# A change to a kernel

A Trainium2 kernel in raw Bass. Each change is traced through the code before it is run; then its result is given, and at the end why.

## The inputs

From the reference program:

~~~python
D_MODEL = 1024
BATCH = 1
SEQ = 256
DEPTH = 1
DEC_BATCH = 8
DEC_SEQ = 4
PAST_LEN = 2048
PAGE_SIZE = 128
HEAD_DIM = 64
D_MIX = D_MODEL
N_HEADS_A = 6
N_HEADS_B = 6
N_GROUPS_C = 4
D_A = N_HEADS_A * HEAD_DIM
D_B = N_HEADS_B * HEAD_DIM
D_C = D_MIX - D_A - D_B
C_GROUP = D_C // N_GROUPS_C
POOL_WINDOWS = (2, 4, 8, 16)
POOL_BUF = max(POOL_WINDOWS) - 1
CONV_A = 3
CONV_B = 31
D_IN = 3 * D_A + 2 * D_B + D_C
IN_SPLITS = (D_A, 2 * D_A, 3 * D_A, 3 * D_A + D_B, 3 * D_A + 2 * D_B)
N_EXPERTS = 64
TOP_K = 8
N_EXPERT_GROUPS = 8
TOPK_GROUPS = 4
D_EXPERT = 256
D_SHARED = 256
ROUTED_SCALE = 2.5
N_MOD = 6
EPS = 1e-6
kernel_name = 'hybrid_conv_pool_moe_adaln_decode_step'
_drawn_inputs = setup_inputs
def setup_inputs(seed: int = 0) -> dict:
    key = jax.random.key(seed)
    ks = iter(jax.random.split(key, 40))
    def nrm(shape, s):
        return jax.random.normal(next(ks), shape, jnp.float32) * s
    L = DEPTH
    return {
        'x_prompt': nrm((BATCH, SEQ, D_MODEL), 1.0),
        'x_sample': nrm((DEC_BATCH, DEC_SEQ, D_MODEL), 1.0),
        'c_prompt': nrm((BATCH, D_MODEL), 1.0),
        'c_sample': nrm((DEC_BATCH, D_MODEL), 1.0),
        'state_conv_a': nrm((L, DEC_BATCH, CONV_A - 1, D_A), 1.0),
        'state_conv_b': nrm((L, DEC_BATCH, CONV_B - 1, D_B), 1.0),
        'state_pool': nrm((L, DEC_BATCH, POOL_BUF, D_C), 1.0),
        'w_ada': nrm((L, D_MODEL, N_MOD * D_MODEL), 0.5 * D_MODEL ** -0.5),
        'b_ada': nrm((L, N_MOD * D_MODEL), 0.02),
        'norm_mix_g': 1.0 + nrm((L, D_MODEL), 0.02),
        'w_in': nrm((L, D_MODEL, D_IN), D_MODEL ** -0.5),
        'conv_a_w': nrm((L, CONV_A, D_A), CONV_A ** -0.5),
        'conv_b_w': nrm((L, CONV_B, D_B), CONV_B ** -0.5),
        'conv_b_bias': nrm((L, D_B), 0.02),
        'ln_b_g': 1.0 + nrm((L, D_B), 0.02),
        'ln_b_b': nrm((L, D_B), 0.02),
        'pool_w': nrm((L, N_GROUPS_C, C_GROUP, C_GROUP), C_GROUP ** -0.5),
        'pool_scale': 1.0 + nrm((L, D_C), 0.1),
        'w_out': nrm((L, D_MIX, D_MODEL), D_MIX ** -0.5),
        'norm_ffn_g': 1.0 + nrm((L, D_MODEL), 0.02),
        'w_router': nrm((L, D_MODEL, N_EXPERTS), D_MODEL ** -0.5),
        'router_bias': nrm((L, N_EXPERTS), 0.01),
        'w_gate': nrm((L, N_EXPERTS, D_MODEL, D_EXPERT), D_MODEL ** -0.5),
        'w_up': nrm((L, N_EXPERTS, D_MODEL, D_EXPERT), D_MODEL ** -0.5),
        'w_down': nrm((L, N_EXPERTS, D_EXPERT, D_MODEL), D_EXPERT ** -0.5),
        'ws_gate': nrm((L, D_MODEL, D_SHARED), D_MODEL ** -0.5),
        'ws_up': nrm((L, D_MODEL, D_SHARED), D_MODEL ** -0.5),
        'ws_down': nrm((L, D_SHARED, D_MODEL), D_SHARED ** -0.5),
        'final_norm_g': 1.0 + nrm((D_MODEL,), 0.02),
    }
def setup_inputs(seed=0):
    import zlib
    import numpy as np
    out = dict(_drawn_inputs(seed))
    spreads = {}
    factors = {'conv_b_bias': 3.368,
     'ln_b_g': 31.863,
     'ln_b_b': 27.723,
     'final_norm_g': 20.378,
     'pool_scale': 5.577,
     'norm_ffn_g': 3.841,
     'router_bias': 2.67}
    for name, (base, spread) in spreads.items():
        noise = np.random.default_rng([zlib.crc32(name.encode()), seed]).standard_normal(out[name].shape)
        drawn = base * np.exp(spread * noise) if base else spread * noise
        out[name] = __import__('jax').numpy.asarray(drawn.astype(out[name].dtype))
    for name, factor in factors.items():
        out[name] = (out[name] * factor).astype(out[name].dtype)
    return out
~~~

## The kernel

This version passes the check below. Parts that the changes do not touch are left out, as marked.

~~~python
from contextlib import ExitStack
import concourse.bass as bass
from concourse import mybir
F32 = mybir.dt.float32
F32R = mybir.dt.float32r
ALU = mybir.AluOpType
ACT = mybir.ActivationFunctionType
AX_X = mybir.AxisListType.X
P = 128
D = 1024
C = D // P
SEQ, NSEQ, STEPS = 256, 8, 4
NS = NSEQ * STEPS
T = SEQ + NS
TT = 96
NT = T // TT
# ... lines 17 to 23 left out
E, F = 64, 256
GROUPS, TOPG = 8, 4
FC = F // P
# ... lines 27 to 29 left out
CAP = 64
MAXQ = E + T * 8 // CAP
NQ = MAXQ + 4
N_SEQ_ALL = NSEQ + 1
class Jobs:
    def __init__(self):
        self.names, self.bank, self.reader = [], {}, {}
    def add(self, name, bank, reader):
        self.names.append(name)
        self.bank[name], self.reader[name] = bank, reader
    def full(self, name):
# ... lines 41 to 44 left out
    def before(self, name):
# ... lines 46 to 98 left out
def layer(nc, x_prompt, x_sample, c_prompt, c_sample, state_a, state_b, state_p, w_ada, b_ada, norm_mix_g,
          w_in, conv_a_w, conv_b_w, conv_b_bias, ln_b_g, ln_b_b, pool_w, pool_scale, w_out, norm_ffn_g,
          w_router, router_bias, w_gate, w_up, w_down, ws_gate, ws_up, ws_down, final_norm_g,
          y_prompt, y_sample, na_p, nb_p, np_p, na_s, nb_s, np_s):
    J = plan_jobs()
    with ExitStack() as ctx:
        ctx.enter_context(nc.allow_non_contiguous_dma(reason="small vectors and state rows"))
        base = (nc.sbuf_base + 63) // 64 * 64
        def at(kb, name, shape, dt=F32):
            size = 4
            for k in shape[1:]:
                size *= k
            assert base + int(kb * 1024) + size <= nc.sbuf_top, name
            return nc.alloc_sbuf_tensor_at(name, shape, dt, offset=base + int(kb * 1024))
        def sem(name):
            return ctx.enter_context(nc.semaphore(name))
        gu_hi = at(0, "gu_hi", [P, 2, C, 2 * F], F32R)
        gu_lo = at(32, "gu_lo", [P, 2, C, 2 * F], F32R)
# ... lines 117 to 123 stand in the diff
        xT = at(161, "xT", [P, C, T])
        h_hi = at(170, "h_hi", [P, C, T], F32R)
        h_lo = at(179, "h_lo", [P, C, T], F32R)
        hid = at(188, "hid", [P, FC, T])
        hid_hi = at(190.25, "hid_hi", [P, FC, T], F32R)
# ... lines 129 to 141 stand in the diff
        w_out_sb = at(113, "w_out_sb", [P, C, D])
        cat = at(152, "cat", [P, C, T])
# ... lines 144 to 162 left out
        ident = at(196.5, "ident", [P, P])
        ones = at(197, "ones", [P, P])
        rstd = at(197.5, "rstd", [P, T])
        smallv = at(198.75, "smallv", [P, 3, C])
# ... lines 167 to 177 stand in the diff
        pw = at(204.5, "pw", [P, CC, P])
        invc = at(205.5, "invc", [P, CC, KP])
        cT = at(205.625, "cT", [P, C, N_SEQ_ALL])
        iota_i = at(206, "iota_i", [P, KP], mybir.dt.int32)
# ... lines 182 to 187 left out
        c_tok = at(88, "c_tok", [N_SEQ_ALL, D])
        c_sil = at(92, "c_sil", [N_SEQ_ALL, D])
        new_rows = at(170, "new_rows", [NS, 6, DA])
        w_rt = at(188, "w_rt", [P, C, E])
        bias_rt = at(190.25, "bias_rt", [TT, E])
        score = at(199, "score", [TT, NT, E])
        sel = at(199.75, "sel", [TT, NT, E])
        biased = at(203.375, "biased", [TT, NT, E])
        rt_a = at(204.125, "rt_a", [TT, NT, E])
        pair = at(204.875, "pair", [TT, NT * GROUPS, GROUPS])
# ... lines 198 to 202 left out
        before = at(207.375, "before", [TT, TT])
        cum = at(203.375, "cum", [P, E])
        tq_a = at(203.625, "tq_a", [P, E])
        tq_b = at(203.875, "tq_b", [P, E])
# ... lines 207 to 213 stand in the diff
        gu_ps = ctx.enter_context(nc.psum_tensor("gu_ps", [P, 4, 512], F32))
        bank4 = ctx.enter_context(nc.psum_tensor("bank4", [P, 512], F32))
        y_ps = ctx.enter_context(nc.psum_tensor("y_ps", [P, 2 * 512], F32))
        bank7 = ctx.enter_context(nc.psum_tensor("bank7", [P, 512], F32))
        bank = [gu_ps[:, i, :] for i in range(4)] + [bank4[:, :], y_ps[:, 0:512], y_ps[:, 512:], bank7[:, :]]
        def tile(name):
            return bank[J.bank[name]]
# ... lines 221 to 231 left out
        pads, pw_z = sem("pads"), sem("pw_z")
# ... lines 233 to 243 left out
        ln_mean, ln_sq_ready = sem("ln_mean"), sem("ln_sq_ready")
        cat_a, cat_b = sem("cat_a"), sem("cat_b")
# ... lines 246 to 259 stand in the diff
        mid_full = sem("mid_full")
        scat_done, gvec_done = sem("scat_done"), sem("gvec_done")
# ... lines 262 to 264 left out
        y_hi_done, y_lo_done = sem("y_hi_done"), sem("y_lo_done")
        down_full = sem("down_full")
# ... lines 267 to 272 stand in the diff
        def load_flag(eng, row, q):
            return eng.value_load(tab[0:1, row, bass.ds(q, 1)], min_val=0, max_val=E - 1)
        block = ctx.enter_context(nc.Block())
        @block.sync
        def _(sp):
            sp.dma_start(c_tok[0:1, :], c_prompt).then_inc(c_in, 16)
            sp.dma_start(c_tok[1:N_SEQ_ALL, :], c_sample).then_inc(c_in, 16)
            xs = x_sample.rearrange("b t d -> (b t) d")
            sp.dma_start(x_tok[:, 0, :], x_prompt[0, 0:TT, :]).then_inc(x_in, 16)
            sp.dma_start(x_tok[:, 1, :], x_prompt[0, TT:2 * TT, :]).then_inc(x_in, 16)
            sp.dma_start(x_tok[0:SEQ - 2 * TT, 2, :], x_prompt[0, 2 * TT:SEQ, :]).then_inc(x_in, 16)
            sp.dma_start(x_tok[SEQ - 2 * TT:TT, 2, :], xs).then_inc(x_in, 16)
            def load_ada(order, group):
                slot = order % 2
                sp.dma_start(ada[slot][:, :, :],
                             w_ada[0, :, group * D:(group + 1) * D].rearrange("(c p) n -> p c n", p=P)
                             ).then_inc(ada_in[slot], 16)
            load_ada(1, 1)
            sp.wait_ge(psum_full, J.full("hist_p"))
            load_ada(0, 0)
            w_in_v = w_in[0].rearrange("(c p) n -> p c n", p=P)
            for i, (a, b) in enumerate(((3 * DA, 3 * DA + 2 * DB), (0, 3 * DA), (3 * DA + 2 * DB, 3 * DA + 2 * DB + DC))):
                sp.dma_start(w_in_sb[:, :, a:b], w_in_v[:, :, a:b]).then_inc(win_in[i], 16)
            sp.wait_ge(psum_full, J.full("mod1"))
            load_ada(1, 2)
            sp.wait_ge(psum_full, J.full("mod0"))
            load_ada(0, 3)
            sp.wait_ge(psum_full, J.full("mod2"))
            load_ada(1, 4)
            sp.wait_ge(psum_full, J.full("mod3"))
            load_ada(0, 5)
            sp.wait_ge(psum_full, J.full("mod4"))
# ... lines 305 to 332 stand in the diff
            sp.dma_start(yp[TT:2 * TT, :], y_tok[:, 1, :]).then_inc(y_out, 16)
            sp.dma_start(yp[2 * TT:SEQ, :], y_tok[0:SEQ - 2 * TT, 2, :]).then_inc(y_out, 16)
            sp.dma_start(ys, y_tok[SEQ - 2 * TT:TT, 2, :]).then_inc(y_out, 16)
            sp.wait_ge(y_out, 64)
            sp.wait_ge(state_out, 16 * (5 + 3 * NSEQ))
        @block.gpsimd
        def _(pool):
            nc.gpsimd.memset(ident[:, :], 0.0).then_inc(ident_z, 1)
            nc.gpsimd.memset(ones[:, :], 1.0).then_inc(consts, 1)
            pool.wait_ge(ident_z, 1)
            nc.gpsimd.affine_select(out=ident[:, :], in_=ident[:, :], compare_op=ALU.not_equal, fill=1.0, base=0,
                                    pattern=[[-1, P]], channel_multiplier=1).then_inc(consts, 1)
            nc.gpsimd.memset(fold[:, :], 0.0).then_inc(ident_z, 1)
            nc.gpsimd.memset(before[:, :], 1.0).then_inc(ident_z, 1)
            pool.wait_ge(ident_z, 3)
            for i in range(2):
                nc.gpsimd.affine_select(out=fold[:, :], in_=fold[:, :], compare_op=ALU.not_equal, fill=1.0,
                                        base=-i * CAP, pattern=[[-1, CAP]], channel_multiplier=1).then_inc(ident_z, 1)
# ... lines 351 to 357 stand in the diff
            nc.gpsimd.memset(pc[:, :, 0:SP], 0.0).then_inc(pads, 1)
            nc.gpsimd.memset(pw[:, :, :], 0.0).then_inc(pw_z, 1)
            nc.gpsimd.iota(iota_i[:, :], pattern=[[1, KP]], base=1, channel_multiplier=0).then_inc(pads, 1)
            nc.gpsimd.memset(lower[:, :, :], 1.0).then_inc(lowmask, 1)
            pool.wait_ge(lowmask, 1)
            nc.gpsimd.affine_select(out=lower[:, :, :], in_=lower[:, :, :], compare_op=ALU.is_ge, fill=0.0, base=-1,
                                    pattern=[[1, GROUPS], [-1, GROUPS]], channel_multiplier=0).then_inc(lowmask, 1)
            for i, v in enumerate((norm_mix_g[0], norm_ffn_g[0], final_norm_g)):
# ... lines 366 to 380 left out
            pool.wait_ge(pads, 6)
# ... lines 382 to 403 left out
            for buf, first, chunks, start, hist in ((ua, 0, CA, WA, SA), (ub, CA, CB, WB, SB), (pc, CA + CB, CC, WP, SP)):
                nc.gpsimd.tensor_copy(steps[:, first:first + chunks, :].rearrange("p m (b l) -> p m b l", b=NSEQ),
# ... lines 406 to 416 left out
            pool.wait_ge(psum_full, J.full("ln_var"))
            pool.dma_start(w_rt[:, :, :], w_router[0].rearrange("(c p) n -> p c n", p=P)).then_inc(router_in, 16)
            pool.dma_start(bias_rt[:, :], router_bias.broadcast_to([TT, E])).then_inc(router_in, 16)
            def gu_low2(n, slot):
# ... lines 421 to 444 stand in the diff
        def modulate_prompt(act, h, i, shift):
            act.wait_ge(xn_ready[i], 1)
# ... lines 447 to 450 left out
        def _(act):
            act.dma_start(rows[0:KB, :], conv_b_w[0]).then_inc(rows_in, 16)
            act.dma_start(rows[KB:KB + KA, :], conv_a_w[0]).then_inc(rows_in, 16)
            for i, v in enumerate((conv_b_bias, ln_b_g, ln_b_b)):
# ... lines 455 to 464 left out
            def ready(name):
                act.wait_ge(psum_full, J.full(name))
                return tile(name)
            for c in range(C):
                nc.scalar.activation(xT[:, c, :], ready(f"x{c}")[:, 0:T], ACT.Copy).then_inc(act_read, 1)
# ... lines 470 to 476 left out
            for m in range(CA):
                nc.scalar.activation(cat[:, CA + m, :], ready(f"xa{m}")[:, 0:T], ACT.Copy).then_inc(act_read, 1)
                ps = ready(f"ca{m}")
                nc.scalar.activation(ua[:, m, SA:WA], ps[:, 0:SEQ], ACT.Copy)
                nc.scalar.activation(ua[:, m, WA:].rearrange("p (b l) -> p b l", b=NSEQ)[:, :, SA:],
                                     ps[:, SEQ:T].rearrange("p (b l) -> p b l", b=NSEQ), ACT.Copy).then_inc(act_read, 1)
                nc.scalar.activation(ba[:, m, :], ready(f"ba{m}")[:, 0:T], ACT.Copy).then_inc(act_read, 1)
            for m in range(CC):
                ps = ready(f"pc{m}")
                nc.scalar.activation(pc[:, m, SP:WP], ps[:, 0:SEQ], ACT.Copy)
                nc.scalar.activation(pc[:, m, WP:].rearrange("p (b l) -> p b l", b=NSEQ)[:, :, SP:],
                                     ps[:, SEQ:T].rearrange("p (b l) -> p b l", b=NSEQ), ACT.Copy).then_inc(act_read, 1)
            for i, (name, rows_n, cols) in enumerate((("new_a_prompt", SA, DA), ("new_a_sample", NS, DA),
                                                      ("new_b_prompt", SB, DB), ("new_b_sample", NS, DB),
                                                      ("new_p_prompt", SP, DC), ("new_p_sample", NS, DC))):
                nc.scalar.activation(new_rows[0:rows_n, i, 0:cols], ready(name)[0:rows_n, 0:cols],
                                     ACT.Copy).then_inc(act_read, 1)
            act.wait_ge(dve_read, J.read("ln_var"))
            nc.scalar.activation(rstd[:, :], rstd[:, :], ACT.Sqrt).then_inc(ln_rt, 1)
            act.wait_ge(lnn, 1)
            act.wait_ge(ua_done, 2 * CA)
# ... lines 498 to 504 stand in the diff
            act.wait_ge(h_sample[1], 1)
            act.wait_ge(h_prompt[1], C)
            act.wait_ge(state_out, 16 * (5 + 3 * NSEQ))
            nc.scalar.activation(h_hi[:, :, :], hT[:, :, :], ACT.Copy).then_inc(h_hi_ready, 1)
            ps = ready("router")
            nc.scalar.activation(score[:, :, :], ps[0:TT, 0:NT * E].rearrange("p (a e) -> p a e", a=NT),
                                 ACT.Sigmoid).then_inc(act_read, 1)
# ... lines 512 to 532 stand in the diff
                    act.wait_ge(y_full, q)
                    act.wait_ge(gvec_done, q)
                    nc.scalar.activation(y_hi[:, :], y_ps[:, :], ACT.Copy, scale=gvec[:, 1 - s:2 - s])\
                        .then_inc(y_hi_done, 1)
                act.wait_ge(mid_full, q + 1)
                nc.scalar.activation(silg[:, :, :], bank[1][:, 0:FC * CAP].rearrange("p (f j) -> p f j", f=FC),
                                     ACT.Silu).then_inc(silg_done, 1)
# ... lines 540 to 572 stand in the diff
                act.wait_ge(yt_full, k + 1)
                nc.scalar.activation(y_tok[:, k // 2, (k % 2) * 512:(k % 2) * 512 + 512], bank[1 + k][0:TT, :],
                                     ACT.Copy).then_inc(y_copied, 1)
        def add_down(q):
            nc.vector.wait_ge(acc_added, q * C + C)
            for c in range(C):
                nc.vector.wait_ge(down_full, q * C + c + 1)
                nc.vector.tensor_tensor(acc[:, c, :], bank[5 + c % 3][:, 0:T], acc[:, c, :], ALU.add)\
                    .then_inc(acc_added, 1)
            nc.vector.wait_ge(acc_added, q * C + 2 * C)
        @block.vector
        def _(dve):
            steps = [0]
            def chain(ins):
                steps[0] += 1
                ins.then_inc(vstep, 1)
                dve.wait_ge(vstep, steps[0])
            def ready(name):
                dve.wait_ge(psum_full, J.full(name))
# ... lines 592 to 594 left out
            dve.wait_ge(pads, 6)
            chain(nc.vector.tensor_copy(place[:, :], place_i[:, :]))
# ... lines 597 to 632 left out
            def rms(h, i, name, shift):
# ... lines 634 to 641 left out
                nc.vector.tensor_tensor(sample(h), sample(h), mod[:, shift, :, 1:].unsqueeze(3)
                                        .broadcast_to([P, C, NSEQ, STEPS]), ALU.add).then_inc(h_sample[i], 1)
# ... lines 644 to 703 left out
            dve.wait_ge(psum_full, J.full("new_b_sample"))
# ... lines 705 to 710 left out
            nc.vector.tensor_tensor(gu_lo[:, 0, 0:CV, :], raw_gu(0)[:, 0:CV, :], gu_hi[:, 0, 0:CV, :].bitcast(F32),
                                    ALU.subtract).then_inc(gu_lo_done, 1)
# ... lines 713 to 727 left out
            for k in range(2 * NT):
                dve.wait_ge(tok_hi_ready, k + 1)
                cols = slice((k % 2) * 512, (k % 2) * 512 + 512)
                nc.vector.tensor_tensor(tok_lo[:, k // 2, cols], ready(f"ht{k}")[0:TT, :],
                                        tok_hi[:, k // 2, cols].bitcast(F32), ALU.subtract).then_inc(dve_read, 1)
# ... lines 733 to 760 left out
            chain(nc.vector.tensor_reduce(gs[:, 0, :], pair[:, :, :], AX_X, ALU.add))
# ... lines 762 to 774 left out
            chain(nc.vector.scalar_tensor_tensor(gates[:, :, :], biased[:, :, :], SCALE,
                                                 gsum[:, 1, :].unsqueeze(2).broadcast_to([TT, NT, E]), ALU.mult,
                                                 ALU.mult))
# ... lines 778 to 784 stand in the diff
                .then_inc(sh_lo, 1)
            ps = ready("rank")
            nc.vector.scalar_tensor_tensor(rankm[:, :, :], ps[0:TT, 0:NT * E].rearrange("p (a e) -> p a e", a=NT), 1.0,
                                           sel[:, :, :], ALU.add, ALU.mult)
            nc.vector.tensor_copy(tq_a[:, :], ps[:, NT * E:NT * E + E]).then_inc(dve_read, 1)
            dve.wait_ge(dve_read, J.read("rank"))
            chain(nc.vector.tensor_scalar(rankm[:, :, :], rankm[:, :, :], -1.0, None, ALU.add))
            chain(nc.vector.tensor_scalar(tq_b[:, :], tq_a[:, :], float(CAP), 1.0, ALU.is_gt, ALU.add))
            for k in range(2, (T - 1) // CAP + 1):
                chain(nc.vector.scalar_tensor_tensor(tq_b[:, :], tq_a[:, :], float(k * CAP), tq_b[:, :], ALU.is_gt,
# ... lines 795 to 811 left out
            chain(nc.vector.tensor_scalar(col[:, 5:6], col[:, 0:1], float(E - 2), None, ALU.is_lt))
            chain(nc.vector.tensor_tensor(col[:, 2:3], col[:, 2:3], col[:, 5:6], ALU.mult))
            chain(nc.vector.tensor_scalar(col[:, 0:1], col[:, 0:1], float(E - 1), None, ALU.min))
            for r, c in enumerate((3, 0, 2, 4)):
                ins = nc.vector.tensor_scalar(diag[:, r, :], ident[:, :], col[:, c:c + 1], None, ALU.mult)
# ... lines 817 to 819 left out
            chain(nc.vector.tensor_copy(base_q[:, :], ps[:, 0:P]))
            nc.vector.tensor_copy(tab[:, :, :], ps[0:1, P:4 * P].rearrange("p (r q) -> p r q", r=3)).then_inc(dve_read, 1)
            dve.wait_ge(dve_read, J.read("tables"))
            nc.vector.tensor_copy(n_chunks[:, :], cum[0:1, E - 1:E]).then_inc(tab_ready, 1)
            dve.wait_ge(tab_ready, 1)
            dve.wait_ge(gu_hi_done, 2)
            nc.vector.tensor_tensor(gu_lo[:, 1, 0:CV, :], raw_gu(1)[:, 0:CV, :], gu_hi[:, 1, 0:CV, :].bitcast(F32),
                                    ALU.subtract).then_inc(gu_lo_done, 1)
# ... lines 828 to 848 stand in the diff
                                                   ALU.mult, ALU.subtract).then_inc(y_lo_done, 1)
                dve.wait_ge(silg_done, q + 1)
                if before:
                    dve.wait_ge(hg_lo_done, q)
                nc.vector.tensor_tensor(hidg[:, :, :], silg[:, :, :],
# ... lines 854 to 872 stand in the diff
                    nc.vector.tensor_tensor(
                        gu_lo[:, bass.ds(slot, 1), 0:CV, :].rearrange("p a c n -> p (a c n)"),
                        gu_raw[:, bass.ds(slot, 1), 0:CV, :, :].rearrange("p a c g f -> p (a c g f)"),
# ... lines 876 to 888 stand in the diff
            chain(nc.vector.tensor_tensor(tmps[:, :, :, :], sample(acc), mod[:, 5, :, 1:].unsqueeze(3)
                                          .broadcast_to([P, C, NSEQ, STEPS]), ALU.mult))
# ... lines 891 to 893 left out
            mean_square(bank[0], D, x2_mean)
# ... lines 895 to 900 left out
        def _(pe):
            def start(name):
                last = J.before(name)
                if last is not None:
                    pe.wait_ge(act_read if J.reader[last] == "act" else dve_read, J.read(last))
# ... lines 906 to 933 left out
            def modulation(order, g):
                slot, nth = order % 2, {1: 1, 0: 1, 2: 2, 3: 2, 4: 3, 5: 3}[g]
                pe.wait_ge(ada_in[slot], 16 * nth)
# ... lines 937 to 1033 left out
            for a in range(NT):
                ins = nc.tensor.matmul(ps[:, NT * E:NT * E + E], ones[0:TT, :], sel[:, a, :], start=(a == 0),
                                       stop=(a == NT - 1))
            done(ins)
            def ring(c, round_):
                if c >= 3:
                    pe.wait_ge(acc_added, round_ * C + C + c - 2)
                return bank[5 + c % 3][:, 0:T]
            pe.wait_ge(sh_lo, 1)
            pe.wait_ge(d_lo_done, 1)
            pe.wait_ge(d_lo2_done, 1)
            for c in range(C):
                cols = slice(c * P, (c + 1) * P)
                exact(ring(c, 0), [((d_hi[:, f, cols], d_lo[:, f, cols]), (hid_hi[:, f, :], hid_lo[:, f, :]))
                                   for f in range(FC)]).then_inc(down_full, 1)
# ... lines 1049 to 1072 stand in the diff
                if before_it:
                    e_before = load_flag(pe, 0, q - 1)
                    pe.wait_ge(hg_lo_done, q)
                    pe.wait_ge(d_lo_done, e_before + 2)
                    pe.wait_ge(d_lo2_done, e_before + 2)
                    pe.wait_ge(acc_added, q * C + C)
                    for half in range(2):
                        cols = slice(half * 512, half * 512 + 512)
                        for f in range(FC):
                            for w in (d_lo, d_hi):
                                ins = nc.tensor.matmul(y_ps[:, cols], hg_hl[:, f, :], w[:, f, cols],
                                                       start=(f == 0 and w is d_lo), stop=(f == FC - 1 and w is d_hi))
                    ins.then_inc(y_full, 1)
                if before_it:
                    pe.wait_ge(scat_done, q)
# ... lines 1088 to 1105 stand in the diff
                    for c in range(C):
                        cols = slice(c * P, (c + 1) * P)
                        ps = ring(c, q)
                        nc.tensor.matmul(ps, y_lo[:, cols], scat[:, 1 - s, :], start=True, stop=False)
                        nc.tensor.matmul(ps, y_hi[:, cols], scat[:, 1 - s, :], start=False, stop=True)\
                            .then_inc(down_full, 1)
# ... lines 1112 to 1123 stand in the diff
            ins.then_inc(x2_square, 1)
            pe.wait_ge(yn_ready, C)
            for a in range(NT):
                for half in range(2):
                    for q in range(4):
                        c = 4 * half + q
                        ins = nc.tensor.transpose(bank[1 + 2 * a + half][0:TT, q * P:(q + 1) * P],
                                                  yT[:, c, a * TT:(a + 1) * TT], ident[:, :])
                    ins.then_inc(yt_full, 1)
_INS = ["x_prompt", "x_sample", "c_prompt", "c_sample", "state_conv_a", "state_conv_b", "state_pool", "w_ada", "b_ada",
        "norm_mix_g", "w_in", "conv_a_w", "conv_b_w", "conv_b_bias", "ln_b_g", "ln_b_b", "pool_w", "pool_scale",
        "w_out", "norm_ffn_g", "w_router", "router_bias", "w_gate", "w_up", "w_down", "ws_gate", "ws_up", "ws_down",
        "final_norm_g"]
_OUTS = [(1, SEQ, D), (NSEQ, STEPS, D), (1, 1, SA, DA), (1, 1, SB, DB), (1, 1, SP, DC),
# ... lines 1138 to 1153 left out
~~~

## The check

Each version is built for the chip and then run in the instruction-level simulator with its race detector on. The run must end, and the outputs must be finite and agree with the reference within bounds. A version can fail by a data race, a semaphore race, a deadlock, NaN or inf, wrong values, a read of memory that it has not written, or a refusal by the build. The simulator fills memory that was never written with NaN and refuses most reads of bytes that still belong to an earlier tile.

## Change 1, to the kernel above

~~~diff
--- before.py
+++ after.py
@@ -117,7 +117,7 @@
         d_hi = at(64, "d_hi", [P, FC, D], F32R)
         d_lo = at(72, "d_lo", [P, FC, D], F32R)
         gu_raw = at(80, "gu_raw", [P, 2, C, 2, F])
-        d_raw = at(112, "d_raw", [P, 2, FC, D])
+        d_raw = at(112, "d_raw", [P, FC, D])
         tok_hi = at(128, "tok_hi", [TT, NT, D], F32R)
         tok_lo = at(140, "tok_lo", [TT, NT, D], F32R)
         acc = at(152, "acc", [P, C, T])
@@ -129,13 +129,15 @@
         hid_lo = at(192.5, "hid_lo", [P, FC, T], F32R)
         y_hi = at(170, "y_hi", [P, D], F32R)
         y_lo = at(174, "y_lo", [P, D], F32R)
-        xg_hl = at(178, "xg_hl", [P, C, 2 * CAP], F32R)
-        gu_tok = at(182, "gu_tok", [P, 2 * F])
-        hg_hl = at(184, "hg_hl", [P, FC, 2 * CAP], F32R)
-        scat = at(185, "scat", [P, 2, T], F32R)
-        silg = at(187.25, "silg", [P, FC, CAP])
-        hidg = at(188, "hidg", [P, FC, CAP])
-        gvec = at(188.5, "gvec", [P, 2])
+        xg_hl = [at(120, "xg_hl0", [P, 2, C, 2 * CAP], F32R),
+                 at(178, "xg_hl1", [P, 2, C, 2 * CAP], F32R)]
+        gu_tok = at(186, "gu_tok", [P, 2 * F])
+        hg_hl = at(188, "hg_hl", [P, FC, 2 * CAP], F32R)
+        scat = at(189, "scat", [P, 2, T], F32R)
+        silg = at(191.25, "silg", [P, FC, CAP])
+        hidg = at(191.75, "hidg", [P, FC, CAP])
+        gvec = at(192.25, "gvec", [P, 2])
+        gate_col = at(192.3125, "gate_col", [TT, 2, 2, NT])
         w_in_sb = at(0, "w_in_sb", [P, C, 3 * DA + 2 * DB + DC])
         x_tok = at(68.25, "x_tok", [TT, NT, D])
         ada = [at(81, "ada0", [P, C, D]), at(113, "ada1", [P, C, D])]
@@ -167,11 +169,11 @@
         gates = at(199, "gates", [TT, NT, E])
         rankm = at(199.75, "rankm", [TT, NT, E])
         fold = at(200.5, "fold", [P, CAP])
-        place = at(200.75, "place", [TT, 2 * CAP])
+        place = at(200.75, "place", [TT, CAP])
         base_q = at(201.25, "base_q", [P, P])
         tab = at(201.75, "tab", [1, 3, P], mybir.dt.int32)
         n_chunks = at(203.25, "n_chunks", [1, 1], mybir.dt.int32)
-        pick = at(203.375, "pick", [TT, 2, NT, 2 * CAP], F32R)
+        pick = at(203.375, "pick", [TT, 2, NT, 2, CAP], F32R)
         gmul = at(203.375, "gmul", [P, C, N_SEQ_ALL])
         vecs = at(203.75, "vecs", [P, 3, 38])
         badaT = at(204.25, "badaT", [P, 6, C])
@@ -207,7 +209,7 @@
         col = at(204.125, "col", [P, 8])
         diag = at(204.25, "diag", [P, 4, P])
         q_iota_i = at(202.75, "q_iota_i", [P, 2], mybir.dt.int32)
-        place_i = at(206.875, "place_i", [TT, 2 * CAP], mybir.dt.int32)
+        place_i = at(206.875, "place_i", [TT, CAP], mybir.dt.int32)
         y_tok = at(0, "y_tok", [TT, NT, D])
         yT = at(16, "yT", [P, C, T])
         sqT = at(32, "sqT", [P, C, T])
@@ -246,14 +248,15 @@
         diff_ready = sem("diff_ready")
         h_hi_ready, h_lo_ready, tok_hi_ready = sem("h_hi_ready"), sem("h_lo_ready"), sem("tok_hi_ready")
         lowmask = sem("lowmask")
-        raw_in = {(k, s): sem(f"{k}_in{s}") for k in ("gu", "d") for s in range(2)}
+        gu_in = [sem("gu_in0"), sem("gu_in1")]
+        d_in = sem("d_in")
         gu_hi_done, d_hi_done = sem("gu_hi_done"), sem("d_hi_done")
         gu_lo_done, d_lo_done = sem("gu_lo_done"), sem("d_lo_done")
         gu_lo2_done, d_lo2_done = sem("gu_lo2_done"), sem("d_lo2_done")
         sh_gu_done, sh_silu, sh_hid, sh_hi, sh_lo = sem("sh_gu_done"), sem("sh_silu"), sem("sh_hid"), sem("sh_hi"), sem("sh_lo")
         sel_ready, diag_ready, tab_ready = sem("sel_ready"), sem("diag_ready"), sem("tab_ready")
-        pick_done = sem("pick_done")
-        xg_full = sem("xg_full")
+        pick_done, gate_col_done = sem("pick_done"), sem("gate_col_done")
+        xg_hi_full, xg_lo_full = sem("xg_hi_full"), sem("xg_lo_full")
         xg_hi_done, xg_lo_done = sem("xg_hi_done"), sem("xg_lo_done")
         gu_full = sem("gu_full")
         gu_tok_done = sem("gu_tok_done")
@@ -267,6 +270,7 @@
         acc_added = sem("acc_added")
         x2_square, x2_mean = sem("x2_square"), sem("x2_mean")
         yn_ready, yt_full, y_copied = sem("yn_ready"), sem("yt_full"), sem("y_copied")
+        gathered = gu_ps[:, 2:4, :].rearrange("p b (c h j) -> p (b c) h j", c=C // 2, h=2)
         def raw_gu(slot):
             return gu_raw[:, slot, :, :, :].rearrange("p c g f -> p c (g f)")
         CV = C - 2
@@ -305,28 +309,32 @@
             sp.dma_start(w_out_sb[:, :, :], w_out[0].rearrange("(c p) n -> p c n", p=P)).then_inc(wout_in, 16)
             sp.wait_ge(psum_full, J.full("mod5"))
             def load_gu(slot, gate, up):
-                sp.dma_start(gu_raw[:, slot, :, 0, :], gate).then_inc(raw_in["gu", slot], 16)
-                sp.dma_start(gu_raw[:, slot, :, 1, :], up).then_inc(raw_in["gu", slot], 16)
-            def load_d(slot, w):
-                sp.dma_start(d_raw[:, slot, :, :], w).then_inc(raw_in["d", slot], 16)
+                sp.dma_start(gu_raw[:, slot, :, 0, :], gate).then_inc(gu_in[slot], 16)
+                sp.dma_start(gu_raw[:, slot, :, 1, :], up).then_inc(gu_in[slot], 16)
+            def load_d(w):
+                sp.dma_start(d_raw[:, :, :], w).then_inc(d_in, 16)
             def expert(w, e):
                 return w[0, bass.ds(e, 1)].rearrange("e (c p) n -> p (e c) n", p=P)
             load_gu(0, ws_gate[0].rearrange("(c p) n -> p c n", p=P), ws_up[0].rearrange("(c p) n -> p c n", p=P))
             load_gu(1, expert(w_gate, 0), expert(w_up, 0))
             sp.wait_ge(psum_full, J.full(f"out{C - 1}"))
-            load_d(0, ws_down[0].rearrange("(c p) n -> p c n", p=P))
-            load_d(1, expert(w_down, 0))
-            def load_item(n, slot):
+            load_d(ws_down[0].rearrange("(c p) n -> p c n", p=P))
+            def load_gu_item(n, slot):
                 sp.wait_ge(gu_lo_done, n - 1)
                 sp.wait_ge(gu_lo2_done, n - 1)
                 load_gu(slot, expert(w_gate, n - 1), expert(w_up, n - 1))
-                sp.wait_ge(d_lo_done, n - 1)
-                sp.wait_ge(d_lo2_done, n - 1)
-                load_d(slot, expert(w_down, n - 1))
+            def load_d_item(n):
+                sp.wait_ge(d_lo_done, n)
+                sp.wait_ge(d_lo2_done, n)
+                load_d(expert(w_down, n - 1))
+            load_gu_item(2, 0)
+            load_d_item(1)
             with sp.Fori(0, (E - 2) // 2) as i:
-                load_item(i * 2 + 2, 0)
-                load_item(i * 2 + 3, 1)
-            load_item(E, 0)
+                load_gu_item(i * 2 + 3, 1)
+                load_d_item(i * 2 + 2)
+                load_gu_item(i * 2 + 4, 0)
+                load_d_item(i * 2 + 3)
+            load_d_item(E)
             sp.wait_ge(y_copied, 2 * NT)
             yp, ys = y_prompt[0], y_sample.rearrange("b t d -> (b t) d")
             sp.dma_start(yp[0:TT, :], y_tok[:, 0, :]).then_inc(y_out, 16)
@@ -351,7 +359,7 @@
                 pool.wait_ge(ident_z, 4 + i)
             nc.gpsimd.affine_select(out=before[:, :], in_=before[:, :], compare_op=ALU.is_ge, fill=0.0, base=-1,
                                     pattern=[[1, TT]], channel_multiplier=-1).then_inc(ident_z, 1)
-            nc.gpsimd.iota(place_i[:, :], pattern=[[0, 2], [1, CAP]], base=0, channel_multiplier=0).then_inc(pads, 1)
+            nc.gpsimd.iota(place_i[:, :], pattern=[[1, CAP]], base=0, channel_multiplier=0).then_inc(pads, 1)
             nc.gpsimd.iota(q_iota_i[:, :], pattern=[[1, 2]], base=0, channel_multiplier=1).then_inc(pads, 1)
             nc.gpsimd.memset(ua[:, :, 0:SA], 0.0).then_inc(pads, 1)
             nc.gpsimd.memset(ub[:, :, 0:SB], 0.0).then_inc(pads, 1)
@@ -421,24 +429,24 @@
                 pool.wait_ge(gu_hi_done, n + 1)
                 nc.gpsimd.tensor_tensor(gu_lo[:, slot, CV:, :], raw_gu(slot)[:, CV:, :],
                                         gu_hi[:, slot, CV:, :].bitcast(F32), ALU.subtract).then_inc(gu_lo2_done, 1)
-            def d_low2(n, slot):
+            def d_low2(n):
                 pool.wait_ge(d_hi_done, n + 1)
-                nc.gpsimd.tensor_tensor(d_lo[:, 1, :], d_raw[:, slot, 1, :], d_hi[:, 1, :].bitcast(F32),
+                nc.gpsimd.tensor_tensor(d_lo[:, 1, :], d_raw[:, 1, :], d_hi[:, 1, :].bitcast(F32),
                                         ALU.subtract).then_inc(d_lo2_done, 1)
             gu_low2(0, 0)
-            d_low2(0, 0)
+            d_low2(0)
             pool.wait_ge(sh_gu_done, 1)
             for c in range(C):
                 nc.gpsimd.memset(acc[:, c, :], 0.0).then_inc(acc_added, 1)
             gu_low2(1, 1)
             gu_low2(2, 0)
             with pool.Fori(0, (E - 2) // 2) as i:
-                d_low2(i * 2 + 1, 1)
+                d_low2(i * 2 + 1)
                 gu_low2(i * 2 + 3, 1)
-                d_low2(i * 2 + 2, 0)
+                d_low2(i * 2 + 2)
                 gu_low2(i * 2 + 4, 0)
-            d_low2(E - 1, 1)
-            d_low2(E, 0)
+            d_low2(E - 1)
+            d_low2(E)
         def rsqrt_root(act, i):
             act.wait_ge(dve_read, J.read(f"rms{i + 1}"))
             nc.scalar.activation(rstd[:, :], rstd[:, :], ACT.Sqrt).then_inc(root[i], 1)
@@ -498,7 +506,7 @@
             for m in range(CB):
                 nc.scalar.activation(cat[:, CA + m, :], vb[:, m, :], ACT.Silu, bias=vecs[:, m, 36:37],
                                      scale=vecs[:, m, 35:36]).then_inc(cat_b, 1)
-            act.wait_ge(raw_in["gu", 0], 32)
+            act.wait_ge(gu_in[0], 32)
             nc.scalar.activation(gu_hi[:, 0, :, :], raw_gu(0), ACT.Copy).then_inc(gu_hi_done, 1)
             rsqrt_root(act, 1)
             modulate_prompt(act, hT, 1, 3)
@@ -512,21 +520,22 @@
             for k in range(2 * NT):
                 nc.scalar.activation(tok_hi[:, k // 2, (k % 2) * 512:(k % 2) * 512 + 512], ready(f"ht{k}")[0:TT, :],
                                      ACT.Copy).then_inc(tok_hi_ready, 1)
-            act.wait_ge(raw_in["d", 0], 16)
-            nc.scalar.activation(d_hi[:, :, :], d_raw[:, 0, :, :], ACT.Copy).then_inc(d_hi_done, 1)
-            act.wait_ge(raw_in["gu", 1], 32)
+            act.wait_ge(d_in, 16)
+            nc.scalar.activation(d_hi[:, :, :], d_raw[:, :, :], ACT.Copy).then_inc(d_hi_done, 1)
+            act.wait_ge(gu_in[1], 32)
             nc.scalar.activation(gu_hi[:, 1, :, :], raw_gu(1), ACT.Copy).then_inc(gu_hi_done, 1)
             act.wait_ge(sh_gu_done, 1)
             nc.scalar.activation(hid[:, :, :], gu_ps[:, 0:FC, 0:T], ACT.Silu).then_inc(sh_silu, 1)
             act.wait_ge(sh_hid, 1)
             nc.scalar.activation(hid_hi[:, :, :], hid[:, :, :], ACT.Copy).then_inc(sh_hi, 1)
-            act.wait_ge(raw_in["gu", 0], 64)
+            act.wait_ge(gu_in[0], 64)
             nc.scalar.activation(gu_hi[:, 0, :, :], raw_gu(0), ACT.Copy).then_inc(gu_hi_done, 1)
-            def gather_high(q):
-                act.wait_ge(xg_full, q + 1)
-                nc.scalar.activation(xg_hl[:, :, 0:CAP], bank[2].rearrange("p (c j) -> p c j", c=C), ACT.Copy)\
+            def gather_high(pair, s):
+                act.wait_ge(xg_hi_full, pair + 1)
+                nc.scalar.activation(xg_hl[s][:, :, :, 0:CAP].rearrange("p h c j -> p c h j"), gathered, ACT.Copy)\
                     .then_inc(xg_hi_done, 1)
-            def act_chunk(q, s, before):
+            def act_chunk(q, r, pair, before):
+                s = r % 2
                 act.wait_ge(gu_full, q + 1)
                 nc.scalar.activation(gu_tok[:, :], bank[0], ACT.Copy).then_inc(gu_tok_done, 1)
                 if before:
@@ -540,33 +549,30 @@
                 nc.scalar.activation(scat[:, s, :], bank[4][:, 0:T], ACT.Copy).then_inc(scat_done, 1)
                 act.wait_ge(hidg_done, q + 1)
                 nc.scalar.activation(hg_hl[:, :, 0:CAP], hidg[:, :, :], ACT.Copy).then_inc(hg_hi_done, 1)
-                gather_high(q + 1)
+                if r % 2 == 0:
+                    gather_high(pair + 1, 1 - r // 2)
                 e = load_flag(act, 0, q)
                 split_d = load_flag(act, 2, q)
                 with act.If(split_d == 1):
-                    slot = (e + 1) % 2
-                    act.wait_ge(raw_in["d", 0], ((e + 1) // 2) * 16 + 16)
-                    act.wait_ge(raw_in["d", 1], ((e + 2) // 2) * 16)
-                    act.wait_ge(gu_full, 1)
-                    nc.scalar.activation(d_hi[:, :, :], d_raw[:, bass.ds(slot, 1), :, :].rearrange("p a f n -> p (a f) n"),
-                                         ACT.Copy).then_inc(d_hi_done, 1)
+                    act.wait_ge(d_in, e * 16 + 32)
+                    nc.scalar.activation(d_hi[:, :, :], d_raw[:, :, :], ACT.Copy).then_inc(d_hi_done, 1)
                 split_gu = load_flag(act, 1, q)
                 with act.If(split_gu == 1):
                     slot = (e + 1) % 2
-                    act.wait_ge(raw_in["gu", 0], ((e + 3) // 2) * 32 + 32)
-                    act.wait_ge(raw_in["gu", 1], ((e + 4) // 2) * 32)
+                    act.wait_ge(gu_in[0], ((e + 3) // 2) * 32 + 32)
+                    act.wait_ge(gu_in[1], ((e + 4) // 2) * 32)
                     act.wait_ge(gu_full, 1)
                     nc.scalar.activation(gu_hi[:, bass.ds(slot, 1), :, :].rearrange("p a c n -> p (a c n)"),
                                          gu_raw[:, bass.ds(slot, 1), :, :, :].rearrange("p a c g f -> p (a c g f)"),
                                          ACT.Copy).then_inc(gu_hi_done, 1)
             act.wait_ge(tab_ready, 1)
             last = act.value_load(n_chunks[0:1, 0:1], min_val=E, max_val=MAXQ)
-            gather_high(0)
-            act_chunk(0, 0, False)
-            with act.Fori(0, MAXQ // 2) as i:
-                with act.If(last > i * 2):
-                    act_chunk(i * 2 + 1, 1, True)
-                    act_chunk(i * 2 + 2, 0, True)
+            gather_high(0, 0)
+            act_chunk(0, 0, 0, False)
+            with act.Fori(0, MAXQ // 4) as i:
+                with act.If(last > i * 4):
+                    for r in range(1, 5):
+                        act_chunk(i * 4 + r, r % 4, i * 2 + r // 2, True)
             act.wait_ge(x2_mean, 1)
             nc.scalar.activation(rstd[:, :], rstd[:, :], ACT.Sqrt).then_inc(root[2], 1)
             for k in range(2 * NT):
@@ -778,7 +784,7 @@
             dve.wait_ge(sh_silu, 1)
             nc.vector.tensor_tensor(hid[:, :, :], hid[:, :, :], gu_ps[:, FC:2 * FC, 0:T], ALU.mult).then_inc(sh_hid, 1)
             dve.wait_ge(d_hi_done, 1)
-            nc.vector.tensor_tensor(d_lo[:, 0, :], d_raw[:, 0, 0, :], d_hi[:, 0, :].bitcast(F32), ALU.subtract)\
+            nc.vector.tensor_tensor(d_lo[:, 0, :], d_raw[:, 0, :], d_hi[:, 0, :].bitcast(F32), ALU.subtract)\
                 .then_inc(d_lo_done, 1)
             dve.wait_ge(sh_hi, 1)
             nc.vector.tensor_tensor(hid_lo[:, :, :], hid[:, :, :], hid_hi[:, :, :].bitcast(F32), ALU.subtract)\
@@ -828,21 +834,27 @@
             dve.wait_ge(gu_hi_done, 3)
             nc.vector.tensor_tensor(gu_lo[:, 0, 0:CV, :], raw_gu(0)[:, 0:CV, :], gu_hi[:, 0, 0:CV, :].bitcast(F32),
                                     ALU.subtract).then_inc(gu_lo_done, 1)
-            def places(q, s, e):
+            def places(q, e, s, half):
                 nc.vector.scalar_tensor_tensor(
-                    pick[:, s, :, :], place[:, :].unsqueeze(1).broadcast_to([TT, NT, 2 * CAP]),
-                    base_q[0:TT, bass.ds(q, 1)], rankm[:, :, bass.ds(e, 1)].broadcast_to([TT, NT, 2 * CAP]),
+                    pick[:, s, :, half, :], place[:, :].unsqueeze(1).broadcast_to([TT, NT, CAP]),
+                    base_q[0:TT, bass.ds(q, 1)], rankm[:, :, bass.ds(e, 1)].broadcast_to([TT, NT, CAP]),
                     ALU.add, ALU.is_equal).then_inc(pick_done, 1)
-            def gather_low(q):
-                dve.wait_ge(xg_full, q + 1)
-                nc.vector.tensor_copy(xg_hl[:, :, CAP:], bank[3].rearrange("p (c j) -> p c j", c=C))\
+                nc.vector.tensor_copy(gate_col[:, s, half, :],
+                                      gates[:, :, bass.ds(e, 1)].rearrange("p a e -> p (a e)")).then_inc(gate_col_done, 1)
+            def gather_low(pair, s):
+                dve.wait_ge(xg_lo_full, pair + 1)
+                nc.vector.tensor_copy(xg_hl[s][:, :, :, CAP:].rearrange("p h c j -> p c h j"), gathered)\
                     .then_inc(xg_lo_done, 1)
-            def dve_chunk(q, s, before):
+            def dve_chunk(q, r, pair, before):
+                s = r % 2
                 e = load_flag(dve, 0, q)
-                e_next = load_flag(dve, 0, q + 1)
-                if before:
-                    dve.wait_ge(mid_full, q)
-                places(q + 1, 1 - s, e_next)
+                split_gu, split_d = load_flag(dve, 1, q), load_flag(dve, 2, q)
+                if r % 2 == 0:
+                    next_experts = [load_flag(dve, 0, q + 2), load_flag(dve, 0, q + 3)]
+                    if before:
+                        dve.wait_ge(mid_full, q)
+                    for half, e_next in enumerate(next_experts):
+                        places(q + 2 + half, e_next, 1 - r // 2, half)
                 if before:
                     dve.wait_ge(y_hi_done, q)
                     nc.vector.scalar_tensor_tensor(y_lo[:, :], y_ps[:, :], gvec[:, 1 - s:2 - s], y_hi[:, :].bitcast(F32),
@@ -854,19 +866,17 @@
                                         bank[1][:, FC * CAP:2 * FC * CAP].rearrange("p (f j) -> p f j", f=FC),
                                         ALU.mult).then_inc(hidg_done, 1)
                 nc.vector.tensor_copy(gvec[:, s:s + 1], bank[1][:, FC * 2 * CAP:FC * 2 * CAP + 1]).then_inc(gvec_done, 1)
-                gather_low(q + 1)
                 dve.wait_ge(hg_hi_done, q + 1)
                 nc.vector.tensor_tensor(hg_hl[:, :, CAP:], hidg[:, :, :], hg_hl[:, :, 0:CAP].bitcast(F32), ALU.subtract)\
                     .then_inc(hg_lo_done, 1)
+                if r % 2:
+                    gather_low(pair + 1, 1 - r // 2)
                 if before:
                     add_down(q)
-                split_d = load_flag(dve, 2, q)
                 with dve.If(split_d == 1):
                     dve.wait_ge(d_hi_done, e + 2)
-                    nc.vector.tensor_tensor(d_lo[:, 0, :], d_raw[:, bass.ds((e + 1) % 2, 1), 0, :]
-                                            .rearrange("p a n -> p (a n)"), d_hi[:, 0, :].bitcast(F32),
+                    nc.vector.tensor_tensor(d_lo[:, 0, :], d_raw[:, 0, :], d_hi[:, 0, :].bitcast(F32),
                                             ALU.subtract).then_inc(d_lo_done, 1)
-                split_gu = load_flag(dve, 1, q)
                 with dve.If(split_gu == 1):
                     slot = (e + 1) % 2
                     dve.wait_ge(gu_hi_done, e + 4)
@@ -876,13 +886,14 @@
                         gu_hi[:, bass.ds(slot, 1), 0:CV, :].bitcast(F32).rearrange("p a c n -> p (a c n)"),
                         ALU.subtract).then_inc(gu_lo_done, 1)
             last = dve.value_load(n_chunks[0:1, 0:1], min_val=E, max_val=MAXQ)
-            places(0, 0, 0)
-            gather_low(0)
-            dve_chunk(0, 0, False)
-            with dve.Fori(0, MAXQ // 2) as i:
-                with dve.If(last > i * 2):
-                    dve_chunk(i * 2 + 1, 1, True)
-                    dve_chunk(i * 2 + 2, 0, True)
+            places(0, 0, 0, 0)
+            places(1, load_flag(dve, 0, 1), 0, 1)
+            gather_low(0, 0)
+            dve_chunk(0, 0, 0, False)
+            with dve.Fori(0, MAXQ // 4) as i:
+                with dve.If(last > i * 4):
+                    for r in range(1, 5):
+                        dve_chunk(i * 4 + r, r % 4, i * 2 + r // 2, True)
             for c in range(C):
                 nc.vector.scalar_tensor_tensor(xT[:, c, 0:SEQ], acc[:, c, 0:SEQ], mod[:, 5, c, 0:1], xT[:, c, 0:SEQ],
                                                ALU.mult, ALU.add)
@@ -1049,24 +1060,33 @@
             pe.wait_ge(diag_ready, 1)
             done(nc.tensor.matmul(start("tables"), ones[:, :], diag[:, :, :].rearrange("p r q -> p (r q)"),
                                   start=True, stop=True))
-            def gather(q, s):
-                pe.wait_ge(pick_done, q + 1)
-                for b, tok in ((2, tok_hi), (3, tok_lo)):
-                    for c in range(C):
-                        for a in range(NT):
-                            ins = nc.tensor.matmul(bank[b][:, c * CAP:(c + 1) * CAP], tok[:, a, c * P:(c + 1) * P],
-                                                   pick[:, s, a, 0:CAP], start=(a == 0), stop=(a == NT - 1))
-                ins.then_inc(xg_full, 1)
-            def pe_chunk(q, s, before_it):
+            def gather(tok, s, full):
+                for c in range(C):
+                    for a in range(NT):
+                        ins = nc.tensor.matmul(gathered[:, c, :, :].rearrange("p h j -> p (h j)"),
+                                               tok[:, a, c * P:(c + 1) * P],
+                                               pick[:, s, a, :, :].rearrange("p h j -> p (h j)"),
+                                               start=(a == 0), stop=(a == NT - 1))
+                ins.then_inc(full, 1)
+            def gather_high(pair, s, first):
+                pe.wait_ge(pick_done, pair * 2 + 2)
+                if not first:
+                    pe.wait_ge(xg_lo_done, pair)
+                gather(tok_hi, s, xg_hi_full)
+            def gather_low(pair, s):
+                pe.wait_ge(xg_hi_done, pair + 1)
+                gather(tok_lo, s, xg_lo_full)
+            def pe_chunk(q, r, pair, before_it):
+                s, half, t = r % 2, r % 2, r // 2
                 e = load_flag(pe, 0, q)
-                pe.wait_ge(xg_hi_done, q + 1)
-                pe.wait_ge(xg_lo_done, q + 1)
+                pe.wait_ge(xg_hi_done, pair + 1)
+                pe.wait_ge(xg_lo_done, pair + 1)
                 pe.wait_ge(gu_lo_done, e + 2)
                 pe.wait_ge(gu_lo2_done, e + 2)
                 slot = (e + 1) % 2
                 for k in range(C):
                     for w in (gu_lo, gu_hi):
-                        ins = nc.tensor.matmul(bank[0], xg_hl[:, k, :],
+                        ins = nc.tensor.matmul(bank[0], xg_hl[t][:, half, k, :],
                                                w[:, bass.ds(slot, 1), k, :].rearrange("p a n -> p (a n)"),
                                                start=(k == 0 and w is gu_lo), stop=(k == C - 1 and w is gu_hi))
                 ins.then_inc(gu_full, 1)
@@ -1088,18 +1108,25 @@
                     pe.wait_ge(gvec_done, q)
                     pe.wait_ge(silg_done, q)
                     pe.wait_ge(hidg_done, q)
-                for a in range(NT):
-                    nc.tensor.transpose(bank[4][:, a * TT:(a + 1) * TT], pick[:, s, a, :].bitcast(F32),
-                                        ident[0:TT, 0:TT])
-                for a in range(NT):
-                    nc.tensor.matmul(bank[1][:, 2 * FC * CAP:2 * FC * CAP + 1], pick[:, s, a, :].bitcast(F32),
-                                     gates[:, a, bass.ds(e, 1)], start=(a == 0), stop=(a == NT - 1))
+                for rows_at in (0, CAP):
+                    for a in range(NT):
+                        nc.tensor.matmul(bank[4][rows_at:rows_at + CAP, a * TT:(a + 1) * TT],
+                                         pick[:, t, a, half, :].bitcast(F32), ident[0:TT, 0:TT], start=True, stop=True)
+                pe.wait_ge(gate_col_done, q + 1)
+                for rows_at in (0, CAP):
+                    for a in range(NT):
+                        nc.tensor.matmul(bank[1][rows_at:rows_at + CAP, 2 * FC * CAP:2 * FC * CAP + 1],
+                                         pick[:, t, a, half, :].bitcast(F32), gate_col[:, t, half, a:a + 1],
+                                         start=(a == 0), stop=(a == NT - 1))
                 pe.wait_ge(gu_tok_done, q + 1)
                 for j in range(2 * FC):
                     ins = nc.tensor.matmul(bank[1][:, j * CAP:(j + 1) * CAP], gu_tok[:, j * P:(j + 1) * P], fold[:, :],
                                            start=True, stop=True)
                 ins.then_inc(mid_full, 1)
-                gather(q + 1, 1 - s)
+                if half == 0:
+                    gather_high(pair + 1, 1 - t, False)
+                else:
+                    gather_low(pair + 1, 1 - t)
                 if before_it:
                     pe.wait_ge(y_hi_done, q)
                     pe.wait_ge(y_lo_done, q)
@@ -1112,12 +1139,13 @@
             pe.wait_ge(dve_read, J.read("tables"))
             pe.wait_ge(tab_ready, 1)
             last = pe.value_load(n_chunks[0:1, 0:1], min_val=E, max_val=MAXQ)
-            gather(0, 0)
-            pe_chunk(0, 0, False)
-            with pe.Fori(0, MAXQ // 2) as i:
-                with pe.If(last > i * 2):
-                    pe_chunk(i * 2 + 1, 1, True)
-                    pe_chunk(i * 2 + 2, 0, True)
+            gather_high(0, 0, True)
+            gather_low(0, 0)
+            pe_chunk(0, 0, 0, False)
+            with pe.Fori(0, MAXQ // 4) as i:
+                with pe.If(last > i * 4):
+                    for r in range(1, 5):
+                        pe_chunk(i * 4 + r, r % 4, i * 2 + r // 2, True)
             pe.wait_ge(sq_ready[2], 1)
             for c in range(C):
                 ins = nc.tensor.matmul(bank[0][:, 0:T], ones[:, :], sqT[:, c, :], start=(c == 0), stop=(c == C - 1))
~~~

### Trace

1. Hunks in order.
- Memory map: `d_raw` becomes [P, FC, D] at 112. `xg_hl` becomes two [P, 2, C, 128] buffers at 120 and 178. `gu_tok`, `hg_hl`, `scat`, `silg`, `hidg` and `gvec` move up; `gate_col` is new.
- `place` and `place_i` shrink to CAP columns. `pick` gains a half axis.
- Semaphores: `gu_in`, `d_in`, `gate_col_done`, `xg_hi_full` and `xg_lo_full`. View: `gathered` over PSUM banks 2 and 3.
- SP: expert loads are reordered, with one down-weight buffer.
- Pool: the iota and `d_low2` change.
- ACT, DVE and PE: gathers run per pair of chunks, high and then low, in banks 2 and 3. Transposes become matmuls on two halves. Loops take four chunks per trip.

2. Bytes. `d_raw` is 2·1024·4 = 8 KiB, 112–120. Each `xg_hl` is 2·8·128·4 = 8 KiB: 120–128 (up to `tok_hi`) and 178–186. `gu_tok` 186–188, `hg_hl` 188–189, `scat` 2304 bytes to 191.25, `silg` to 191.75, `hidg` to 192.25. `gvec` takes 196864–196872; `gate_col` takes 196928–196976, below `hid_lo` at 197120. No two of them meet, and `pick` keeps 3072 bytes.

3. The new places lie over `hid` (188–190.25) and, newly, `hid_hi` (190.25–192.5). Can `gate_col`, written by DVE in `places(0, 0, 0, 0)`, strike `hid_hi` while PE reads it in the shared down product? PE issues that product before `start("tables")`. DVE has copied the tables product into `tab` before `places`, so that matmul had finished. The Trainium skill's TensorE page states that matmuls start and complete in program order, so the reads are over. `scat`, `silg` and `hg_hl` are written by ACT only after a later `mid_full`. `xg_hl1` covers old `h_hi` and `h_lo` bytes, whose products also precede tables. `xg_hl0` covers old `w_out_sb` bytes, whose last reader precedes the router.

4. SP loads. The order is gu0, gu1, d0, gu2, d1, then per trip gu(2i+3), d(2i+2), gu(2i+4), d(2i+3). i=0: gu3, d2, gu4, d3. i=30: gu63, d62, gu64, d63. Then d64. `load_d_item(n)` waits `d_lo_done` and `d_lo2_done` ≥ n, so items 0..n−1 have been split by both engines before the single buffer is overwritten. Both low parts follow `d_hi_done`, so ACT's read is covered too. Only one load on `d_in` is ever in flight, and ACT's `e * 16 + 32` is exactly item e+1: e=0 gives 32, e=63 gives 1040 = 65·16.

5. Can SP's single queue now block? The split of d for expert e needs d(e+1), which follows gu(e+2); that load needs `gu_lo_done` ≥ e+1, reached in the prologue or at an earlier expert. The split of gu(e+3) needs SP past d(e+1), which needs `d_lo_done` ≥ e+1, from expert e−1. For e=0: gu3 needs `gu_lo_done` 2 (DVE prologue), and d1 needs item 0. For e=61: gu64 follows d62. Nothing there waits on its own successor. Pool's order d1, gu3, d2, gu4 agrees.

6. Indices. MAXQ = 64 + 36 = 100; 25 trips cover q = 1..100, with q%4 = r%4. `pair` = 2i + r//2: q=1→0, 2→1, 3→1, 4→2, 100→50, which is q//2 each time. `t = r // 2` with r%4 passed is pair%2. At q=100, `places` reads tables at 102 and 103, inside 128 columns. With last=n, trips with 4i<n reach q≥n, so chunk n−1's down products are issued.

7. Up to three chunks beyond n now run. Do they add anything? The expert is clamped to 63; the base in `col[:, 3:4]` and the flag in `col[:, 4:5]` come from lines left out. The old loop already ran chunk n always, and n+1 when n is odd. No printed line shows a match for a later base, so this stays an unproved risk.

8. Pick and gate column. The prologue makes `pick_done` 2, and each even chunk adds 2. At q=0 PE's `gather_high(1, 1, False)` waits 4, met by `places` 2 and 3 in DVE chunk 0. At q=2 DVE waits `mid_full` 2 and then writes slot 0, last read by chunks 0 and 1; PE issues those reads before chunk 1's `mid_full`, so the slot is free. `gate_col` follows the same slots, and `gate_col_done` ≥ q+1 covers entry q.

9. Gather banks. High(p) waits `xg_lo_done` ≥ p, so DVE has read low(p−1). Low(p) waits `xg_hi_done` ≥ p+1, so ACT has read high(p). Trips: q=0 high(1), q=1 low(1), q=2 high(2). ACT reads high(1) in its chunk 0 and DVE reads low(1) in its chunk 1; PE chunk 2 asks for 2 and 2. No two engines are in banks 2 and 3 together. `gathered` puts c=0..3 in bank 2 and 4..7 in bank 3, 128 columns each, so no matmul crosses a bank. The start of each c clears bits only after the previous c's group has finished.

10. Rewriting `xg_hl[1 - t]` for pair p+1 strikes pair p−1's weights. ACT does it in even chunk q after `gu_full` ≥ q+1, which follows chunk q−1's products. DVE's half comes later, after `xg_lo_full`, itself behind that.

11. Deadlock in an even chunk: DVE's `places` needs only `mid_full` q; PE's high then runs; ACT's gather needs it after `hg_hi_done` has been raised. Odd chunk: PE's low needs ACT's earlier even chunk; DVE reads it before `add_down(q)`, and PE issues the down products after it. No cycle appears.

12. Operands. The transposes become matmuls with M=64 into partitions 0–63 and 64–127, K=96. The TensorE page allows output starts at 0/32/64/96 as column tiles, and both share one row tile. Each half accumulates in its own quadrants. `pick` is 0 or 1, so multiplying by the identity is exact. In `bank[1]`, the later starts clear bits but not the gate column's data. DVE and ACT copies use three free dims with matching shapes [P, 8, 2, 64].

13. Removed waits. ACT's `gu_full` ≥ 1 in the split is implied by `gu_full` ≥ q+1. DVE's `mid_full` in odd chunks guarded only `pick`, which is not written there. `d_hi` is rewritten after `mid_full` q+1, past chunk q's `y_ps` products.

14. End. The last q is a multiple of 4, so a final high gather is left in banks 2 and 3. ACT reads it before its last Sqrt, and the final transposes follow `yn_ready`, which comes after that. The bank is free by then.

15. Forecast: no fault stands. The riskiest new access is `gate_col` over `hid_hi`, closed by the tables product that DVE consumes first. What remains is the unseen table lines for padding chunks and the builder's register needs with four unrolled chunks. A pass is expected.

Verdict before the run: it passes the check (chance of passing: 82 in 100).

### Result

The version deadlocked.

~~~text
DeadlockException: Deadlock detected!
simulate(): machine quiescent with 43 timeline(s) still parked — deadlock:
  core 0 I-2166: parked on SemWait { wait: SyncWait { sync_type: semaphore, id: 188, ant_name: Some("down_full"), wait_mode: sem_ge_reg, wait_value: None, wait_reg: Some("DVE_tmp_2163") }, receive_overhead_ns: 7 }
  core 0 I-227: parked on SemWait { wait: SyncWait { sync_type: semaphore, id: 159, ant_name: Some("d_lo_done"), wait_mode: sem_ge_reg, wait_value: None, wait_reg: Some("SP_tmp_216") }, receive_overhead_ns: 0 }
  core 0 I-380: parked on SemWait { wait: SyncWait { sync_type: semaphore, id: 157, ant_name: Some("d_hi_done"), wait_mode: sem_ge_reg, wait_value: None, wait_reg: Some("Pool_tmp_377") }, receive_overhead_ns: 35 }
  core 0 I-4118: parked on SemWait { wait: SyncWait { sync_type: semaphore, id: 174, ant_name: Some("xg_hi_done"), wait_mode: sem_ge_reg, wait_value: None, wait_reg: Some("PE_tmp_4115") }, receive_overhead_ns: 29 }
[cut]
~~~

## Trying a fix

The message parks PE on `xg_hi_done` and DVE on `down_full`. Change 1 sets `half = r % 2` at the top of `pe_chunk`, but the kept loop `for half in range(2):` around the `y_ps` products rebinds that Python name. With `before_it` true, `half` is therefore 1 afterwards, in even chunks too. Chunk 2 then calls `gather_low(2, 0)`, which waits for `xg_hi_done` 3. ACT's third increment needs `xg_hi_full` 3, which only the skipped `gather_high` would raise. PE stops before its down products, so DVE stays in `add_down(2)`; the waits of SP and Pool follow. The same clobber selects the wrong half of `pick` and `gate_col` in even chunks. The loop needs its own name: that mends all these uses at once. No other printed loop in `pe_chunk` rebinds a name needed later.

~~~diff
--- before.py
+++ after.py
@@ -1097,6 +1097,6 @@
                     pe.wait_ge(d_lo2_done, e_before + 2)
                     pe.wait_ge(acc_added, q * C + C)
-                    for half in range(2):
-                        cols = slice(half * 512, half * 512 + 512)
+                    for y_half in range(2):
+                        cols = slice(y_half * 512, y_half * 512 + 512)
                         for f in range(FC):
                             for w in (d_lo, d_hi):
~~~

With its own loop name, `half` stays `r % 2`. Chunk 2 issues `gather_high(2, 0, False)`, whose waits are `pick_done` 6 and `xg_lo_done` 2, both met, and ACT and DVE follow in step. The column slices are unchanged, and no count or byte is added. The remaining risk is a fault in code the deadlock never reached: the padding chunks beyond `last`, or the first reuse of a `pick` or `xg_hl` slot. The orderings recounted for those reuses hold, so a pass is likely. Chance of passing: 86 in 100.

The patched version passed the check.

The run confirms that the renamed loop cures the fault: even chunks again take their own branch and half, with no order added and nothing of the change given up. The patched version was not run on a chip. Two phrases need correcting. "wrong half" "in even chunks" excepts chunk 0, which skips the loop. The first `pick` reuse is not "code the deadlock never reached": DVE rewrites slot 0 before `add_down(2)`.

## Why change 1 failed

The rule is Python scoping, seen in the code: a `for` loop assigns its name in the enclosing function, and the value outlives the loop. In the kernel before the change, `half` inside `pe_chunk` was that loop's name alone. A chip would hang too: the program holds an unsatisfiable wait, which the Trainium skill's page on debugging hangs lists as a cause of hangs.

The trace in hindsight. Step 9 went wrong: "q=2 high(2)" took `half` from its assignment line without carrying it through the body. The unchanged lines `for half in range(2):` and `cols = slice(half * 512, half * 512 + 512)`, printed in the kernel's listing though not in the diff, stand between the assignment and `if half == 0:`.

Step 11's "PE's high then runs" holds only for chunk 0, and its "No cycle appears" is false from chunk 2. Step 14's "a final high gather is left in banks 2 and 3" is false for the same reason: every chunk from 1 on would ask for a low gather. The patched version makes both hold. Step 12 approved the operands' shapes but missed which half `pick[:, t, a, half, :]` and `gate_col[:, t, half, a:a + 1]` select after that loop. Step 13's "past chunk q's `y_ps` products" should say the products issued during chunk q, which belong to chunk q−1.

To carry over. When an edit adds a local name to a Python kernel builder, search the rest of that function, unchanged lines included, for a loop that assigns the same name before the new uses, and evaluate each use on the trips that enter that loop, with the value that the loop leaves.
